# A change to a kernel

A Trainium2 kernel in Tile. Each change is traced through the code before it is run; then its result is given, and at the end why.

## The inputs

From the reference program:

~~~python
D_MODEL = 1024
BATCH = 1
SEQ = 1024
DEPTH = 2
HEAD_DIM = 64
NSA_HEADS = 8
NSA_KV_HEADS = 2
CMP_LEN = 32
CMP_STRIDE = 16
SEL_LEN = 64
SEL_TOPK = 16
NSA_WINDOW = 512
SWA_HEADS = 8
SWA_KV_HEADS = 2
SWA_WINDOW = 128
Q_BLOCK = 128
MLSTM_HEADS = 4
MLSTM_QK_DIM = 128
MLSTM_V_DIM = 256
MLSTM_CHUNK = 64
CONV_WIDTH = 4
FFN_HIDDEN = -(-8 * D_MODEL // (3 * 256)) * 256
RMS_EPS = 1e-6
NEG_INF = -1e30
FORCE_SCORE = 1e9
NSA_REP = NSA_HEADS // NSA_KV_HEADS
SWA_REP = SWA_HEADS // SWA_KV_HEADS
AB_SPLITS = (NSA_HEADS * HEAD_DIM,) + (NSA_KV_HEADS * HEAD_DIM,) * 6 + (NSA_HEADS * 3, SWA_HEADS * HEAD_DIM, SWA_KV_HEADS * HEAD_DIM, SWA_KV_HEADS * HEAD_DIM)
AB_IN = sum(AB_SPLITS)
AB_MIX = (NSA_HEADS + SWA_HEADS) * HEAD_DIM
C_SPLITS = (2 * MLSTM_HEADS * MLSTM_QK_DIM, MLSTM_HEADS * MLSTM_V_DIM, MLSTM_HEADS * MLSTM_V_DIM, MLSTM_HEADS, MLSTM_HEADS)
C_IN = sum(C_SPLITS)
C_MIX = MLSTM_HEADS * MLSTM_V_DIM
kernel_name = 'nsa_swasink_mlstm_hybrid'
~~~

The reference program's inputs, by name, type and shape:

~~~text
x: float32 [1, 1024, 1024]
norm_mix: float32 [2, 1024]
norm_ffn: float32 [2, 1024]
ffn_w_gate: float32 [2, 1024, 2816]
ffn_w_up: float32 [2, 1024, 2816]
ffn_w_down: float32 [2, 2816, 1024]
ab_w_in: float32 [1, 1024, 2072]
ab_gate_bias: float32 [1, 24]
nsa_pos_k: float32 [1, 32, 64]
nsa_pos_v: float32 [1, 32, 64]
nsa_cmp_k_w1: float32 [1, 2048, 64]
nsa_cmp_k_w2: float32 [1, 64, 64]
nsa_cmp_v_w1: float32 [1, 2048, 64]
nsa_cmp_v_w2: float32 [1, 64, 64]
swa_sinks: float32 [1, 8]
ab_w_out: float32 [1, 1024, 1024]
c_w_in: float32 [1, 1024, 3080]
c_conv_w: float32 [1, 4, 1024]
c_conv_b: float32 [1, 1024]
c_igate_bias: float32 [1, 4]
c_fgate_bias: float32 [1, 4]
c_w_out: float32 [1, 1024, 1024]
final_norm: float32 [1024]
~~~

## The kernel

This version passes the check below. Parts that the changes do not touch are left out, as marked.

~~~python
import numpy as np
import concourse.bass as bass
import concourse.tile as tile
from concourse import mybir
from concourse.masks import make_identity
from itertools import chain
F32 = mybir.dt.float32
F32R = mybir.dt.float32r
AF = mybir.ActivationFunctionType
OP = mybir.AluOpType
AX = mybir.AxisListType
PSUM = bass.MemoryType.PSUM
D, T, P, H5 = 1024, 1024, 128, 512
NC = D // P
FFN = 2816
NEG = -1e30
EPS = 1e-6
ORDER = (3, 2, 1, 0)
PAGES = {"h": 16, "k": 20, "w": 12, "f": 16, "q": 8}
PAGE = 520
EB = 12
OX = ((0, 0), (0, 0), (0, 1), (0, 1))
class Net:
    def __init__(self, tc, a, out):
        self.tc, self.nc, self.a, self.out = tc, tc.nc, a, out
        self.attn = False
        self.hq = [None, None]
        self.xq = {}
    def page(self, tag, name, dt=F32, w=H5):
        return self.pg.tile([P, PAGE], dt, name=name, tag=tag, bufs=PAGES[tag])[:, :w]
    def pair(self, tag, name):
        return self.page(tag, name, F32R), self.page(tag, name, F32R)
    def resid(self, hf, c):
        if c % 4 == 0:
            self.hq[hf] = self.pg.tile([P, 4, PAGE], F32, name="r", tag="r", bufs=4)
        return self.hq[hf][:, c % 4, :H5]
    def acc(self, name="acc"):
        if self.attn == "sinks":
            return self.ps.tile([P, H5], F32, name=name, tag="pb", bufs=3)
        if self.attn:
            return self.ps.tile([P, H5], F32, name=name, tag="pa", bufs=2)
        return self.ps.tile([P, H5], F32, name=name, tag="acc", bufs=3)
    def tmp_ps(self, name="tp"):
        if self.attn:
            return self.ps.tile([P, H5], F32, name=name, tag="T", bufs=2)
        return self.ps.tile([P, H5], F32, name=name, tag="tp", bufs=3)
    def setup(self, ctx):
        tc, nc = self.tc, self.nc
        self.cst = ctx.enter_context(tc.tile_pool(name="cst", bufs=1))
        self.wp = ctx.enter_context(tc.tile_pool(name="wp", bufs=2))
        self.pg = ctx.enter_context(tc.tile_pool(name="pg", bufs=1))
        self.sm = ctx.enter_context(tc.tile_pool(name="sm", bufs=4))
        self.ps = ctx.enter_context(tc.tile_pool(name="ps", bufs=4, space=PSUM))
        self.dr = ctx.enter_context(tc.tile_pool(name="dr", bufs=1, space=bass.MemoryType.DRAM))
    def consts(self):
        nc, a = self.nc, self.a
        c = self.cst.tile([P, 5 * PAGE], F32, name="consts")
# ... lines 58 to 64 left out
        rows = self.wp.tile([80, P], F32, name="vrows", tag="vrows", bufs=1)
# ... lines 66 to 75 left out
    def flat(ap):
        n = 1
        for s in ap.shape:
            n *= s
        return bass.AP(tensor=ap.tensor, offset=ap.offset, ap=[[1, n]])
    def v(self, name, i):
        c = self.col[name] + i
        return self.vec[:, c:c + 1]
    def hi_copy(self, out, in_, eng="pool"):
        nc = self.nc
        if eng == "pool":
            nc.gpsimd.tensor_scalar(out, in_, 1.0, 0.0, op0=OP.mult, op1=OP.add)
        elif eng == "act":
            nc.scalar.copy(out, in_)
        else:
            nc.vector.tensor_copy(out, in_)
    def lo_sub(self, out, in_, hi):
        self.nc.vector.tensor_tensor(out, in_, hi.bitcast(F32), op=OP.subtract)
    def parts(self, x, tag, eng, to=None):
        hi, lo = to or self.pair(tag, "hi")
        self.hi_copy(hi, x, eng)
        self.lo_sub(lo, x, hi)
        return hi, lo
    def load_raw(self, src, kc=8):
        st = self.raw_w()
        st = st.rearrange("p k n -> p (k n)").rearrange("p (k n) -> p k n", k=kc)
        self.last_raw = self.nc.sync.dma_start(st, src.rearrange("(k p) n -> p k n", p=P))
        return st
    def load_w(self, src, kc, width=256):
        nc = self.nc
        st = self.raw_w()
        self.last_w = nc.sync.dma_start(st[:, :kc, :width], src.rearrange("(k p) n -> p k n", p=P))
        return [st[:, :kc, i:min(i + P, width)] for i in range(0, width, P)]
    def raw_w(self):
        t = self.wp.tile([P, 4 * PAGE], F32, name="ws", tag="ws")
        return t[:, :2048].rearrange("p (k n) -> p k n", k=8)
    def both_w(self):
        t = self.wp.tile([P, 4 * PAGE], F32R, name="whl", tag="whl")
        return t[:, :2048].rearrange("p (i k n) -> p i k n", i=2, k=8)
    def small_w(self):
        t = self.wp.tile([P, 2 * PAGE], F32R, name="wh", tag="wh", bufs=4)
        return t[:, :1024].rearrange("p (i k n) -> p i k n", i=2, k=4)
# ... lines 118 to 130 left out
    def product(self, ps, w, xs, start=True, stop=True):
        nc = self.nc
        n = len(xs)
        for k, (xh, xl) in enumerate(xs):
            nc.tensor.matmul(ps, w[:, 0, k], xh, start=(start and k == 0), stop=False)
            nc.tensor.matmul(ps, w[:, 0, k], xl, start=False, stop=False)
            nc.tensor.matmul(ps, w[:, 1, k], xh, start=False, stop=(stop and k == n - 1))
    def product_steps(self, ps, w, xs):
        for k in range(0, len(xs), 2):
            for i in (k, k + 1):
                xh, xl = xs[i]
                self.nc.tensor.matmul(ps, w[:, 0, i], xh, start=i == 0, stop=False)
                self.nc.tensor.matmul(ps, w[:, 0, i], xl, start=False, stop=False)
                self.nc.tensor.matmul(ps, w[:, 1, i], xh, start=False, stop=i == len(xs) - 1)
            if k + 2 < len(xs):
                yield
    def load_narrow(self, cols, width):
        nc = self.nc
        st = self.raw_w()
        nc.vector.memset(st[:, :, :width], 0.0)
        for src, c in cols:
            nc.sync.dma_start(st[:, :, c:c + src.shape[1]], src.rearrange("(k p) n -> p k n", p=P))
        w = self.both_w()
        hi = w[:, 0, :, 0:width]
        self.hi_copy(hi, st[:, :, :width], "act")
        self.lo_sub(w[:, 0, :, width:2 * width], st[:, :, :width], hi)
        return w[:, 0, :, 0:2 * width]
    def narrow(self, w, hf, out, n, page):
        nc = self.nc
        width = w.shape[2] // 2
        ps = self.tmp_ps()
        for k, (xh, xl) in enumerate(self.xs[hf]):
            nc.tensor.matmul(ps[:2 * width], w[:, k], xh, start=k == 0, stop=False)
            nc.tensor.matmul(ps[:2 * width], w[:, k], xl, start=False, stop=k == NC - 1)
        rb = self.rb(hf)
        nc.vector.tensor_tensor(page, ps[width:width + n], rb[width:width + n], op=OP.mult)
        nc.vector.tensor_tensor(out, ps[:n], rb[:n], op=OP.mult)
        nc.vector.tensor_add(out, out, page)
    def norm_begin(self):
        self.xs = [[None] * NC for _ in range(2)]
        self.sq = [None, None]
    def rsqrt(self, out, ss):
        nc = self.nc
        nc.vector.tensor_scalar(ss, ss, 1.0 / D, EPS, op0=OP.mult, op1=OP.add)
        nc.scalar.activation(out, ss, AF.Ln)
        nc.scalar.activation(out, out, AF.Exp, scale=-0.5)
        nc.vector.tensor_mul(ss, ss, out)
        nc.vector.scalar_tensor_tensor(ss, ss, -0.5, out, op0=OP.mult, op1=OP.mult)
        nc.vector.scalar_tensor_tensor(out, ss, 1.5, out, op0=OP.add, op1=OP.mult)
    def norm_chunk(self, h, hf, c, gname, gi):
        self.norm_parts(h, hf, c, gname, gi)
        self.square(h, hf)
    def norm_parts(self, h, hf, c, gname, gi):
        nc = self.nc
        g = self.v(gname, gi * NC + c)
        xh, xl = self.xpair(hf)
        self.last_parts = nc.gpsimd.tensor_scalar(xh, h, g, 0.0, op0=OP.mult, op1=OP.add)
        nc.vector.scalar_tensor_tensor(xl, h, g, xh.bitcast(F32), op0=OP.mult, op1=OP.subtract)
        self.xs[hf][c] = (xh, xl)
    def square(self, h, hf):
        nc = self.nc
        if self.sq[hf] is None:
            self.sq[hf] = self.rms[hf]
            nc.scalar.activation(self.sq[hf], h, AF.Square)
        else:
            t = self.page("w", "sqt")
            nc.scalar.activation(t, h, AF.Square)
            nc.vector.tensor_add(self.sq[hf], self.sq[hf], t)
    def norm_end(self):
        self.rbs = [None, None]
    def rb(self, hf):
        if self.rbs[hf] is None:
            nc = self.nc
            p = self.acc("nrm") if self.attn else self.ps.tile([P, H5], F32, name="nrm", tag="ts", bufs=3)
# ... lines 205 to 215 left out
    def times_r(self, out, ps, hf, scale=1.0):
        nc = self.nc
        if scale == 1.0:
            nc.vector.tensor_tensor(out, ps, self.rb(hf), op=OP.mult)
        else:
            nc.vector.scalar_tensor_tensor(out, ps, scale, self.rb(hf), op0=OP.mult, op1=OP.mult)
# ... lines 222 to 225 left out
        def load(hf, i):
            for j in range(4):
                t = self.xt[hf, i, j] = self.page("k", "xt", w=H5)
                nc.sync.dma_start(t, x[hf * H5 + j * P:hf * H5 + (j + 1) * P, i * H5:(i + 1) * H5])
# ... lines 230 to 239 left out
    def begin(self):
        nc, xt = self.nc, self.xt
        self.hs = self.dr.tile([22, P, T], F32, name="hs")
        self.spill = self.dr.tile([NC, P, T], F32, name="spill")
        self.sd = self.dr.tile([11, P, 4, H5], F32, name="sd")
        self.xs = [[None] * NC for _ in range(2)]
        self.rbs = []
        for hf in range(2):
            ss = self.sm.tile([P, 4, 2], F32, name="ss", bufs=1)
# ... lines 249 to 259 left out
            r = self.sm.tile([P, 2, 4], F32, name="r1", bufs=1)
# ... lines 261 to 268 left out
            nc.scalar.copy(rb, p)
            self.rbs.append(rb)
    def attn_consts(self):
        nc, a = self.nc, self.a
        misc = self.misc = self.at.tile([P, 4 * PAGE], F32, name="misc")
        self.misc2 = self.small[:, 0:131]
        self.kvc = self.at.tile([P, 2 * PAGE], F32R, name="kvc")[:, :3 * P]
# ... lines 276 to 291 left out
    def xpair(self, key):
        t = self.xq.pop(key, None)
        if t is None:
            t = self.xq[key] = self.pg.tile([P, 4, PAGE], F32R, name="x", tag="oh" if key == "oh" else "x",
                                              bufs=4 if key == "oh" else 8)
            return t[:, 0, :H5], t[:, 1, :H5]
        return t[:, 2, :H5], t[:, 3, :H5]
    def oxpair(self, hf, i):
        if i == 0:
            self.oq[hf] = self.pg.tile([P, 4, PAGE], F32R, name="ox", tag="ox", bufs=6)
        return self.oq[hf][:, 2 * i, :H5], self.oq[hf][:, 2 * i + 1, :H5]
    def four(self):
        t = self.pg.tile([P, 4, PAGE], F32, name="m", tag="m", bufs=4)
        return [t[:, i, :H5] for i in range(4)]
    def kv_page(self, br, g, i):
        if (br, g) not in self.kv:
            self.kv[br, g] = self.pg.tile([P, 4, PAGE], F32R, name="kv", tag="kv", bufs=6)
        return self.kv[br, g][:, i, :H5]
    def build_k(self, kf, br, hf):
        nc = self.nc
        for g in range(2):
            k = self.kv_page(br, g, hf)
            s, o = slice(64 * g, 64 * g + 64), slice(64 - 64 * g, 128 - 64 * g)
            self.hi_copy(k[s], kf[s], "act")
            self.lo_sub(k[o], kf[s], k[s])
            self.K[br, g, hf] = k
    def build_v(self, vf, br, hf):
        nc = self.nc
        p = self.tmp_ps()
        for j in range(4):
            nc.tensor.transpose(p[:, j * P:(j + 1) * P], vf[:, j * P:(j + 1) * P], self.ident)
        pv = p.rearrange("p (j g d) -> p j g d", j=4, g=2)
        for g in range(2):
            vt = self.kv_page(br, g, 2 + hf)
            vv = vt.rearrange("p (j h d) -> p j h d", j=4, h=2)
            nc.scalar.copy(vv[:, :, 0], pv[:, :, g])
            nc.vector.tensor_tensor(vv[:, :, 1], pv[:, :, g], vv[:, :, 0].bitcast(F32), op=OP.subtract)
            self.V[br, g, hf] = vt
    def ab_in(self):
# ... lines 331 to 333 left out
        self.qs = self.dr.tile([2, 2, H5, T], F32, name="qs")
        self.kvs = {}
        QA, KC, VC, KS, VS, KW, VW, G, QB, KB, VB = (0, 512, 640, 768, 896, 1024, 1152, 1280, 1304, 1816, 1944)
        def q_tile(kind, mt):
            def f(ps, hf):
                q = self.page("w", "qf")
                self.times_r(q, ps, hf, 0.125)
                qh, ql = self.parts(q, "w", "act")
                for i, t in enumerate((qh, ql)):
                    nc.sync.dma_start(self.qs[kind, i, mt * P:(mt + 1) * P, hf * H5:(hf + 1) * H5], t.bitcast(F32))
            return f
        def k_tile(br):
            def f(ps, hf):
                kf = self.page("w", "kf")
                self.times_r(kf, ps, hf)
                self.build_k(kf, br, hf)
            return f
        def v_tile(br):
            def f(ps, hf):
                vf = self.page("w", "vf")
                self.times_r(vf, ps, hf)
                self.build_v(vf, br, hf)
            return f
        def c_tile(kv):
            def f(ps, hf):
                if hf == 0:
                    self.kvs[kv] = self.at.tile([P, 1040], F32, name="kvs", bufs=1)
                for g in range(2):
                    s = slice(64 * g, 64 * g + 64)
                    for q in range(2):
                        nc.vector.tensor_tensor(self.kvs[kv][64 * q:64 * q + 64, g * H5 + hf * 256:g * H5 + (hf + 1) * 256],
                                                ps[s, q::2], self.rb(hf)[s, q::2], op=OP.mult)
                if hf:
                    self.compress(kv)
            return f
        def g_part():
            w = self.load_narrow([(w_in[:, G:G + 24], 0)], 32)
            for hf in range(2):
# ... lines 372 to 379 left out
                nc.vector.tensor_scalar(self.ig[:, hf * 4:hf * 4 + 4].rearrange("p a b -> p (a b)"), p[:, :96],
                                        1.0, None, op0=OP.add)
                yield
        def part(c0, fs):
            ws = self.w_first if c0 == KB else self.load_w(w_in[:, c0:c0 + 256], NC)
            order = [(0, 0), (1, 0), (0, 1), (1, 1)] if c0 == KB else [(0, 0), (0, 1), (1, 0), (1, 1)]
            sw = {}
            for i, hf in order:
                if i not in sw:
                    sw[i] = self.split_w(ws[i])
                ps = self.acc()
                yield from self.product_steps(ps, sw[i], self.xs[hf])
                fs[i](ps, hf)
                yield
        first = [(KB, [k_tile(2), v_tile(2)]), (QB, [q_tile(1, 0), q_tile(1, 1)])]
        second = [(QB + 256, [q_tile(1, 2), q_tile(1, 3)]), (KC, [c_tile(0), c_tile(1)]),
                  (KS, [k_tile(0), v_tile(0)]), (KW, [k_tile(1), v_tile(1)]), (QA, [q_tile(0, 0), q_tile(0, 1)])]
        third = [(QA + 256, [q_tile(0, 2), q_tile(0, 3)])]
        first, second, third = [[part(*x) for x in xs] for xs in (first, second, third)]
        return chain(first[0], g_part(), first[1]), chain(*second), chain(*third)
    def log_sigmoid(self, out, z):
        nc = self.nc
        n = z.shape[0]
        t = self.page("w", "lst")[0:n, 0:z.shape[1]]
        nc.vector.scalar_tensor_tensor(t, z, -1.0, z, op0=OP.mult, op1=OP.min)
        nc.scalar.activation(t, t, AF.Exp)
        nc.scalar.activation(t, t, AF.Ln, bias=1.0)
        nc.vector.scalar_tensor_tensor(out, z, 0.0, t, op0=OP.min, op1=OP.subtract)
    def compress(self, kv):
# ... lines 409 to 429 left out
        nc.scalar.activation(s, ps[:64, :P], AF.Silu, bias=bias)
        po = self.tmp_ps()
        if kv == 0:
            nc.tensor.matmul(po[:64, :P], w2, s, start=True, stop=True)
        for g in range(2):
            if kv == 0:
                c = slice(64 * g, 64 * g + nb)
                k = self.kvc[:, 64 * g:64 * g + 64]
                nc.vector.memset(k.bitcast(F32), 0.0)
                nc.scalar.copy(k[0:64, :nb], po[:64, c])
                nc.vector.tensor_tensor(k[64:128, :nb], po[:64, c], k[0:64, :nb].bitcast(F32), op=OP.subtract)
                self.Kc[g] = k
            else:
                c = slice(64 * g, 64 * g + 64)
                nc.tensor.matmul(po[:nb, c], s[:, 64 * g:64 * g + nb], w2, start=True, stop=True)
                vt = self.kvc[:, P + P * g:2 * P + P * g]
                nc.vector.memset(vt.bitcast(F32), 0.0)
                nc.scalar.copy(vt[:nb, 0:64], po[:nb, c])
                nc.vector.tensor_tensor(vt[:nb, 64:128], po[:nb, c], vt[:nb, 0:64].bitcast(F32), op=OP.subtract)
                self.Vc[g] = vt
    def load_q(self, kind, g, n):
        nc = self.nc
        q = self.pg.tile([P, 2, PAGE], F32R, name="qa", tag="qa", bufs=4)
        qa, qb = q[:, 0, :H5], q[:, 1, :H5]
        for i, t in enumerate((qa, qb)):
            src = self.qs[kind, i, 256 * g:256 * g + 256, n * P:(n + 1) * P].rearrange("(r d) q -> d r q", d=64)
            for k in range(2):
                self.last_q = nc.sync.dma_start(t[64 * k:64 * k + 64].bitcast(F32).rearrange("d (r q) -> d r q", r=4), src)
        return qa, qb
    def key_parts(self, br, g, lo, hi):
        out, at = [], 0
        while lo <= hi:
            hf = lo // 4
            e = min(hi, hf * 4 + 3)
            out.append((self.K[br, g, hf][:, (lo % 4) * P:(e % 4 + 1) * P], at))
            at += (e - lo + 1) * P
            lo = e + 1
        return out
    def units(self, kind, g, n):
        def vals(br, first):
            return [self.V[br, g, j // 4][:, (j % 4) * P:(j % 4 + 1) * P] for j in range(first, n + 1)]
        mks, mkw = (m.rearrange("p a b -> p (a b)") for m in (self.mks, self.mkw))
        if kind == 0:
            first = max(0, n - 4)
            w, ww = (n + 1) * P, (n + 1 - first) * P
            return [(0, [(self.Kc[g], 0)], 64, self.mkc[:, 56 - 8 * n:120 - 8 * n], [self.Vc[g]]),
                    (1, self.key_parts(0, g, 0, n), w, mks[:, 1024 - w:], vals(0, 0)),
                    (2, self.key_parts(1, g, first, n), ww, mkw if n >= 4 else mks[:, 1024 - ww:], vals(1, first))]
        first = max(0, n - 1)
        w = (n + 1 - first) * P
        return [(3, self.key_parts(2, g, first, n), w, self.mkw[:, 0:5:4] if n else self.mkw[:, 4], vals(2, first))]
    def pinned(self, ins):
        return self.tc.keep_in_program_order(ins)
    def scores(self, q, unit, g, n):
        nc = self.nc
        br, parts, w, mask, _ = unit
        qa, qb = q
        st = self.sm.tile([P, 4, 4], F32, name="st", bufs=6)
        es = []
        two = br < 3 and n >= 4
        def tile():
            if two:
                return self.ps.tile([P, 2 * H5], F32, name="S", bufs=2)
            return self.ps.tile([P, H5], F32, name="S1", bufs=3)
        def products(p, at, r):
            for k, c in parts:
                for i, qq in enumerate((qa, qb)):
                    nc.tensor.matmul(p[:, at + c:at + c + k.shape[1]], qq[:, r * P:(r + 1) * P], k,
                                     start=i == 0, stop=i == 1, skip_group_check=True)
        nm, l = st[:, 0], st[:, 1]
        if br == 0:
            p = tile()
            for r in range(4):
                products(p, 64 * r, r)
            yield st, es
            s = p[:, :256].rearrange("p (r k) -> p r k", r=4)
            nc.vector.tensor_tensor(s, s, mask[:, None, :].to_broadcast([P, 4, 64]), op=OP.add)
            nc.vector.tensor_reduce(nm, s, AX.X, OP.max, negate=True)
            if n == 0:
                nc.vector.tensor_scalar(nm, nm, 1e20, None, op0=OP.min)
            ec = self.page("w", "ec", w=256).rearrange("p (r k) -> p r k", r=4)
            for r in range(4):
                nc.scalar.activation(ec[:, r], s[:, r], AF.Exp, bias=nm[:, r:r + 1], accum_out=l[:, r:r + 1])
                es.append(ec[:, r])
            yield st, es
            return
        at = max(0, n - 4) * P if br == 2 and two else 0
        per = 2 if w <= 256 else 1
        ss = []
        for r in range(4):
            if r % per == 0:
                p = tile()
            c = at + r % per * 256
            products(p, c, r)
            s = p[:, c:c + w]
            sv = s.rearrange("p (a b) -> p a b", a=mask.shape[1]) if len(mask.shape) == 3 else s
            nc.vector.tensor_tensor_reduce(sv, sv, mask, -1.0, 1e20, OP.add, OP.min, nm[:, r:r + 1])
            ss.append(s)
            if br < 3:
                if g == 0 and n < 4:
                    if r % per == 0:
                        e2 = self.page("k", "e")
                    e = e2[:, r % per * 256:r % per * 256 + w]
                else:
                    e = self.pg.tile([P, 2 * PAGE], F32, name="e", tag="e", bufs=EB)[:, :w]
                nc.scalar.activation(e, s, AF.Exp, bias=nm[:, r:r + 1], scale=-1.0, accum_out=l[:, r:r + 1])
                es.append(e)
            yield st, es
        if br == 3:
            nc.vector.tensor_tensor(nm, nm, self.sink[:, 1, 4 * g:4 * g + 4], op=OP.min)
            for r in range(4):
# ... lines 541 to 543 left out
                nc.scalar.activation(e, ss[r], AF.Exp, bias=nm[:, r:r + 1], scale=-1.0, accum_out=l[:, r:r + 1])
                es.append(e)
            yield st, es
    def weights(self, unit, g, n, st, es):
        nc = self.nc
        br, _, w, _, _ = unit
        nm, l, t, f = (st[:, i] for i in range(4))
        if br == 3:
            nc.vector.tensor_tensor(t, nm, self.sink[:, 0, 4 * g:4 * g + 4], op=OP.add)
            nc.scalar.activation(t, t, AF.Exp)
            nc.vector.tensor_tensor(t, t, l, op=OP.add)
        else:
            ig = self.ig[:, n, g * 12:(g + 1) * 12].rearrange("p (r b) -> p b r", b=3)[:, br]
            if n == 0:
                nc.vector.scalar_tensor_tensor(t, l, 0.5, ig, op0=OP.max, op1=OP.mult)
            else:
                nc.vector.tensor_tensor(t, l, ig, op=OP.mult)
        nc.vector.reciprocal(f, t)
        for r in range(4):
            self.last_scale = nc.gpsimd.tensor_scalar(es[r][:, :w], es[r][:, :w], f[:, r:r + 1], 0.0, op0=OP.mult, op1=OP.add)
    def values(self, unit, es, po, first, last):
        nc = self.nc
        br, _, w, _, vals = unit
        n = min(P, w)
        late = None
        def products(j, v, eh, el):
            self.pinned(nc.tensor.matmul(po, v[:n], eh[:n], start=first and j == 0, stop=False))
            self.pinned(nc.tensor.matmul(po, v[:n], el[:n], start=False, stop=last and j == len(vals) - 1))
        for j, v in enumerate(vals):
            tp = self.tmp_ps("T")
            for r in range(4):
                t = nc.tensor.transpose(tp[:n, r * P:(r + 1) * P], es[r][:, j * P:j * P + n], self.ident)
                if r == 0:
                    self.pinned(t)
            eh, el = self.pair("k", "eh")
            nc.scalar.copy(eh[:n], tp[:n])
            nc.vector.tensor_tensor(el[:n], tp[:n], eh[:n].bitcast(F32), op=OP.subtract)
            if late:
                products(*late)
            late = j, v, eh, el
            yield
        yield lambda: products(*late)
    def outputs(self, kind, g, n, po):
        nc = self.nc
        t = self.page("w", "ot")
        o = self.page("w", "o", F32R)
        nc.scalar.copy(o[0:64], po[0:64])
        nc.vector.tensor_tensor(t[64:128], po[0:64], o[0:64].bitcast(F32), op=OP.subtract)
        nc.vector.tensor_tensor(o[64:128], po[64:128], t[64:128], op=OP.add)
        r0 = (kind * 8 + 4 * g) * 64
        for i in range(2):
            nc.sync.dma_start(self.os[i, r0:r0 + 256, n * P:(n + 1) * P].rearrange("(r d) q -> d r q", d=64),
                              o[64 * i:64 * i + 64].bitcast(F32).rearrange("d (r q) -> d r q", r=4))
    def blocks(self, todo):
        work, pos = [], []
        for i, b in enumerate(todo):
            sizes = [1, b[2] + 1, min(b[2], 4) + 1] if b[0] == 0 else [min(b[2], 1) + 1]
            for k, size in enumerate(sizes):
                work.append((b, k, k == len(sizes) - 1))
                pos.append((i + sum(sizes[:k]) / sum(sizes), size / sum(sizes)))
        pos += [(len(todo) + i, 1) for i in range(2)]
        qs, done, late = {}, [], None
        def ahead(i):
            if i < len(todo):
                qs[todo[i]] = self.load_q(*todo[i])
        ahead(0)
        ahead(1)
        for i in range(len(work) + 2):
            tiles, sc = iter(()), iter(())
            per = 1
            if i > 1:
                b, k, last = work[i - 2]
                unit = done[i - 2][2]
                if k == 0:
                    po = self.acc("po")
                tiles = self.values(unit, done[i - 2][1], po, k == 0, last)
                per = -(-len(unit[4]) // 4)
            if i < len(work):
                b, j, _ = work[i]
                if j == 0:
                    ahead(todo.index(b) + 2)
                    us = self.units(*b)
                sc = self.scores(qs[b], us[j], b[1], b[2])
            if 0 < i <= len(work):
                st, es, u = done[i - 1]
                self.weights(u, work[i - 1][0][1], work[i - 1][0][2], st, es)
            res, end = None, None
            self.attn = "sinks" if pos[i][0] < 24 else "nsa"
            for r in range(5):
                res = next(sc, res)
                if r == 0 and late:
                    late()
                    late = None
                for k in range(per):
                    x = next(tiles, None)
                    if callable(x):
                        end = x
                    yield pos[i][0] + pos[i][1] * (r * per + k + 1) / (5 * per)
            for x in tiles:
                if callable(x):
                    end = x
            for res in sc:
                pass
            if i < len(work):
                done.append((*res, us[j]))
            if end:
                def late(end=end, args=work[i - 2][0], po=po, last=work[i - 2][2]):
                    end()
                    if last:
                        self.outputs(*args, po)
        late()
    def mixer_ab(self):
        nc, tc = self.nc, self.tc
        self.Kc, self.Vc = {}, {}
        self.attn = "sinks"
        with tc.tile_pool(name="at", bufs=1) as self.at:
            self.attn_consts()
            self.os = self.dr.tile([2, 1024, T], F32, name="os")
            first, second, third = self.ab_in()
            for _ in first:
                pass
            self.h = [[None] * NC for _ in range(2)]
            todo = [(1, g, n) for g in range(2) for n in range(8)]
            todo += [(0, 0, n) for n in range(4)] + [(0, 1, n) for n in range(4)]
            todo += [(0, g, n) for n in range(4, 8) for g in range(2)]
            def squares(steps):
                for done in steps:
                    if done:
                        if done[0] == 0:
                            self.norm_begin()
                            self.norm_end()
                        self.square(self.h[0][done[0]], 0)
                    yield
                self.rb(0)
                yield
            def parts():
                for c in range(NC):
                    with self.tc.issue_after(self.last_scale.ins):
                        self.norm_parts(self.h[0][c], 0, c, "nf", 0)
                    yield
            beside = [(0.0, 0.0, 13.6, 80, second), (14.0, 14.0, 17.8, 16, third),
                      (18.0, 18.6, 26.4, 32, self.ab_out(range(4, 8), (0, 1))),
                      (26.9, 27.8, 31.0, 17, squares(self.ab_out(range(0, 4), (0,)))),
                      (31.8, 32.4, 33.9, 9, self.ab_out(range(0, 2), (1,))), (32.4, 32.4, 33.9, 8, parts())]
            done = [0] * len(beside)
            for at in self.blocks(todo):
                for i, (load, start, end, steps, gen) in enumerate(beside):
                    want = max(steps * (at - start) / (end - start), at >= load)
                    while done[i] < want and next(gen, self) is not self:
                        done[i] += 1
            for _ in chain(*(x[4] for x in beside)):
                pass
            self.attn = False
            last = self.ab_out(range(2, 4), (1,))
            next(last)
            head = self.ffn_head(0)
            next(head)
            self.B = {}
            for step in last:
                if step:
                    self.square(self.h[1][step[0]], 1)
            self.rb(1)
            for hf in range(2):
                self.park(hf)
            self.scaled(0, 1)
            next(head)
            self.scaled(0, 0)
    def ab_out(self, chunks, hfs):
        nc = self.nc
        w_out = self.a["ab_w_out"][0]
        c0, n = chunks[0], len(chunks)
        xs = {hf: [] for hf in hfs}
        for hf in hfs:
            for c in chunks:
                t = self.xpair("oh")
                with self.behind():
                    for i in range(2):
                        nc.sync.dma_start(t[i].bitcast(F32), self.os[i, c * P:(c + 1) * P, hf * H5:(hf + 1) * H5])
                xs[hf].append(t)
        yield
        for c2 in range(4):
            ws = self.load_w(w_out[P * c0:P * (c0 + n), c2 * 256:(c2 + 1) * 256], n)
            for i in range(2):
                c = c2 * 2 + i
                w = self.split_w(ws[i])
                for hf in hfs:
                    if c0 == 4:
                        h = self.h[hf][c] = self.resid(hf, c)
                        with self.behind():
                            nc.sync.dma_start(h, self.spill[c][:, hf * H5:(hf + 1) * H5])
                    h = self.h[hf][c]
                    ps = self.acc()
                    yield from self.product_steps(ps, w, xs[hf])
                    nc.vector.tensor_add(h, h, ps)
                    yield c, hf
    def behind(self):
        return self.tc.issue_after(self.last_q.ins)
# ... lines 741 to 761 left out
    def hid_out(self, u, m, hf):
        return self.nc.sync.dma_start(self.hs[m][:, hf * H5:(hf + 1) * H5], u)
    def gated(self, wg, wu, hf, m):
        nc = self.nc
        pg = self.acc("pg")
        self.product(pg, wg, self.xs[hf])
        self.rb(hf)
        pu = self.acc("pu")
        self.product(pu, wu, self.xs[hf])
        g = self.page("w", "g")
        self.times_r(g, pg, hf)
        self.silu = nc.scalar.activation(g, g, AF.Silu)
        u = self.page("w", "u")
# ... lines 775 to 777 left out
    def ffn_head(self, layer):
        for i in range(2):
            w = [self.split_w(self.load_w(self.a[f"ffn_w_{n}"][layer][:, i * P:(i + 1) * P], NC, P)[0]) for n in ("gate", "up")]
            self.gated(*w, 0, i)
            yield
    def operand(self, name, j, x):
        if j % 2 == 0:
            t = self.pg.tile([P, 4, PAGE], F32R, name="y", tag="y", bufs=16)
            self.B.setdefault(name, [])
            self.B[name] += [(t[:, i, :H5], t[:, i + 1, :H5]) for i in (0, 2)]
        hi, lo = self.B[name][j]
        self.hi_copy(hi, x, "act")
        self.lo_sub(lo, x, hi)
    def scaled(self, layer, hf):
        for k in range(2):
            for j in range(4):
                x = self.h[hf][4 * k + j]
                self.nc.vector.scalar_tensor_tensor(x, x, self.v("nf", layer * NC + 4 * k + j), self.rb(hf),
                                                    op0=OP.mult, op1=OP.mult)
                if hf or k == 0:
                    self.operand(f"B{k + 1}{hf + 1}", j, x)
# ... lines 799 to 816 left out
    def half_parts(self, w):
        t = self.small_w()
        self.hi_copy(t[:, 0], w, "act")
        self.lo_sub(t[:, 1], w, t[:, 0])
        return t
    def half_products(self, ps, w, x, first=True, last=True, t=None):
        nc = self.nc
        if t is None:
            t = self.half_parts(w)
        for k, (xh, xl) in enumerate(x):
            nc.tensor.matmul(ps, t[:, 0, k], xh, start=first and k == 0, stop=False, skip_group_check=True)
            nc.tensor.matmul(ps, t[:, 0, k], xl, start=False, stop=False, skip_group_check=True)
            nc.tensor.matmul(ps, t[:, 1, k], xh, start=False, stop=last and k == 3, skip_group_check=True)
    def wino(self, st, out, between=None):
        nc = self.nc
        a11, a12, a21, a22 = (st[:, 4 * k:4 * k + 4, P * m:P * m + P] for m in range(2) for k in range(2))
        def pair():
            t = self.pg.tile([P, 2, PAGE], F32, name="s", tag="s", bufs=3)
            return [t[:, i, :H5].rearrange("p (k m) -> p k m", k=4) for i in range(2)]
        def combine(t, x, y, op):
            nc.vector.tensor_tensor(t, x, y, op=op)
        def bank():
            return self.ps.tile([P, H5], F32, name="wb", bufs=6)
        def prod(ps, w, n, first=True, t=None):
            self.half_products(ps, w, self.B[n], first, t=t)
        t = [None] * 4
        if between:
            t[0] = self.half_parts(a11)
        s1, s2 = pair()
        combine(s1, a21, a22, OP.add)
        combine(s2, s1, a11, OP.subtract)
# ... lines 848 to 860 left out
        out(0, 0, a, c11)
        s3, s4 = pair()
        combine(s3, a11, a21, OP.subtract)
        prod(b, s3, "T3", False)
# ... lines 865 to 876 left out
    def gated2(self, wg, wu, m, between=None):
        nc = self.nc
        sts = [self.load_raw(w) for w in (wg, wu)]
        def gate(i, hf, c, to):
            self.silu = nc.scalar.activation(to, c, AF.Silu)
        def up(i, hf, c, to):
            nc.vector.tensor_mul(to, g[i][hf], c)
            t = self.hid_out(to, m + i, hf)
            if (i, hf) == (0, 0):
                self.first_up = t
        g = self.wino(sts[0], gate, between)
        self.wino(sts[1], up)
    def gated_rest(self, wg, wu):
        nc = self.nc
        sts = [self.load_raw(w) for w in (wg, wu)]
        for i in range(2):
            p = []
            for st in sts:
                p.append(self.acc("pr"))
                for k in range(2):
                    self.half_products(p[-1], st[:, 4 * k:4 * k + 4, P * i:P * i + P], self.B[f"B{k + 1}2"], k == 0, k == 1)
# ... lines 898 to 901 left out
    def park(self, hf):
        for c in range(NC):
            self.nc.sync.dma_start(self.spill[c][:, hf * H5:(hf + 1) * H5], self.h[hf][c])
    def ffn(self, layer, last, head=False):
        nc, a = self.nc, self.a
        wg, wu, wd = (a[f"ffn_w_{n}"][layer] for n in ("gate", "up", "down"))
        if not head:
            if last:
                self.park_tokens()
            else:
# ... lines 912 to 914 left out
            steps = self.ffn_head(layer)
            next(steps)
            self.scaled(layer, 1)
            next(steps)
            self.scaled(layer, 0)
        self.gated_rest(wg[:, :2 * P], wu[:, :2 * P])
        for m in range(2, 22, 2):
            self.gated2(wg[:, m * P:(m + 2) * P], wu[:, m * P:(m + 2) * P], m, self.sums if m == 2 else None)
            for k in (m // 2 - 1, 10)[:1 + (m == 18)]:
                self.weight_sums(wd, k)
        if last:
            with self.tc.issue_after(self.silu.ins):
                nc.scalar.preload_act_table_set("natural_log_exp_and_others")
        else:
            self.norm_begin()
        self.down(wd, layer, last)
        self.norm_end()
    def park_tokens(self):
        nc = self.nc
        self.tokens = self.dr.tile([T, D], F32, name="tokens")
        for n in range(8):
            for i in range(2):
                p = self.tmp_ps()
                for q in range(4):
                    nc.tensor.transpose(p[:, q * P:(q + 1) * P], self.h[n // 4][i * 4 + q][:, n % 4 * P:(n % 4 + 1) * P],
                                        self.ident)
                t = self.page("w", "ht")
                nc.scalar.copy(t, p)
                nc.sync.dma_start(self.tokens[n * P:(n + 1) * P, i * H5:(i + 1) * H5], t)
    def weight_sums(self, wd, k):
        nc = self.nc
        st = self.raw_w().rearrange("p (j a) b -> p j (a b)", j=2)
        nc.sync.dma_start(st, wd.rearrange("(j k p) n -> k p j n", j=2, p=P)[k])
        a11, a21, a12, a22 = (st[:, j, m * H5:(m + 1) * H5] for j in range(2) for m in range(2))
        t = self.pg.tile([P, 4, PAGE], F32, name="m", tag="m", bufs=4)
        s1, s2, s3, s4 = (t[:, i, :H5] for i in range(4))
        nc.vector.tensor_add(s1, a21, a22)
        nc.vector.tensor_sub(s2, s1, a11)
        nc.vector.tensor_sub(s3, a11, a21)
        nc.vector.tensor_sub(s4, a12, s2)
        nc.sync.dma_start(self.sd[k], t[:, :, :H5])
    def down_block(self, k, hf):
        out = []
        for i in range(0, 11, 4):
            n = min(4, 11 - i)
            t = self.pg.tile([P, 4, PAGE], F32, name="hb", tag="hb", bufs=12)
            nc = self.nc
            with self.tc.issue_after(self.first_up.ins):
                self.last_hb = nc.sync.dma_start(t[:, :n, :H5], self.hs[11 * k + i:11 * k + i + n, :, hf * H5:(hf + 1) * H5]
                                                 .rearrange("k p t -> p k t"))
            out.append(t)
        return out
    def down_product(self, ps, a, b, last, first, end):
        nc = self.nc
        xo, wo = {}, {}
        def mm(i, k):
            s = slice(i * P, i * P + P)
            (xh, xl), (wh, wl) = xo[k], wo[k]
            if last:
                parts = (xh[:, s], wh), (xl[:, s], wh), (xh[:, s], wl)
            else:
                parts = (wh[:, s], xh), (wh[:, s], xl), (wl[:, s], xh)
            for q, (l, r) in enumerate(parts):
                nc.tensor.matmul(ps[i], l, r, start=first and k == 0 and q == 0, stop=end and k == 10 and q == 2,
                                 skip_group_check=True)
        for k in range(0, 11, 2):
# ... lines 981 to 985 left out
            for src, to, tag, eng in ((b(k, n), xo, "xo", "act"), (st[:, k % 4:k % 4 + n], wo, "wo", "pool")):
                t = self.pg.tile([P, 4, PAGE], F32R, name=tag, tag=tag, bufs=3)
# ... lines 988 to 1000 left out
    def down(self, wd, layer, last):
        nc = self.nc
        add, sub = nc.vector.tensor_add, nc.vector.tensor_sub
        def rows(k, m):
            return lambda i, n: wd[k * 1408 + i * P:k * 1408 + (i + n) * P, m * H5:(m + 1) * H5].rearrange("(k p) d -> p k d", p=P)
        def sums(i):
            return lambda k, n: self.sd[k:k + n, :, i].rearrange("k p d -> p k d")
        def raw(b):
            return lambda k, n: b[k // 4][:, k % 4:k % 4 + n, :H5]
        def diff(out, x, y):
            def f(k, n):
                o, p, q = (raw(b)(k, n) for b in (out, x, y))
                sub(o, p, q)
                return o
            return f
        def bank():
            return [self.ps.tile([P, H5], F32, name="dn", bufs=8) for _ in range(4)]
        if last:
            f = self.a["final_norm"]
            fin = self.rms
            ss = self.sm.tile([P, 8, 4], F32, name="fs", bufs=1)
        h = {}
        def residual(m, hf):
            with self.tc.issue_after(self.last_dn.ins):
                if last:
                    t = self.pg.tile([P, 4, PAGE], F32, name="ht", tag="ht", bufs=4)
                    src = self.tokens[hf * H5:(hf + 1) * H5, m * H5:(m + 1) * H5].rearrange("(i p) d -> p i d", p=P)
                else:
                    t = self.pg.tile([P, 4, PAGE], F32, name="r", tag="r", bufs=4)
                    src = self.spill[4 * m:4 * m + 4, :, hf * H5:(hf + 1) * H5].rearrange("c p t -> p c t")
                nc.sync.dma_start(t[:, :, :H5], src)
            h[m, hf] = [t[:, i, :H5] for i in range(4)]
            return h[m, hf]
        def done(m, hf, i):
            x = h[m, hf][i]
            if last:
                n = hf * 4 + i
                nc.scalar.activation(self.page("w", "sqf"), x, AF.Square, accum_out=ss[:, n, m:m + 1])
                if (m, hf) in ((0, 1), (1, 0)):
                    self.final(n, (h[0, hf][i], h[1, hf][i]), ss[:, n], fin)
            else:
                c = 4 * m + i
                nc.sync.dma_start(self.spill[c][:, hf * H5:(hf + 1) * H5], x)
                self.norm_chunk(x, hf, c, "nm", layer + 1)
# ... lines 1045 to 1086 left out
    def final(self, n, h, ss, fin):
        nc = self.nc
        nc.vector.tensor_add(ss[:, 2:3], ss[:, 0:1], ss[:, 1:2])
        self.rsqrt(ss[:, 3:4], ss[:, 2:3])
        for i in range(2):
            if i or n < 4:
                nc.vector.scalar_tensor_tensor(h[i], h[i], ss[:, 3:4], fin[i], op0=OP.mult, op1=OP.mult)
            else:
                nc.scalar.activation(h[i], h[i], AF.Copy, scale=ss[:, 3:4])
                nc.gpsimd.tensor_tensor(h[i], h[i], fin[i], op=OP.mult)
            nc.sync.dma_start(self.out[0, n * P:(n + 1) * P, i * H5:(i + 1) * H5], h[i])
    def mixer_c(self):
        with self.tc.tile_pool(name="ml", bufs=1) as self.ml:
            self.c_body()
        self.mix_out(self.a["c_w_out"][0], 1, self.ox)
    def c_gates(self):
# ... lines 1103 to 1105 left out
        ml = lambda shape, name: self.ml.tile(shape, F32, name=name)
# ... lines 1107 to 1171 left out
        self.Md = self.dr.tile([32, P], F32, name="Md")
# ... lines 1173 to 1180 left out
        for i, _ in enumerate(self.c_in(0)):
# ... lines 1182 to 1192 left out
        for _ in self.c_og(3):
            pass
    def c_in(self, h):
# ... lines 1196 to 1201 left out
        for i in range(2):
# ... lines 1203 to 1205 left out
            for hf in range(2):
# ... lines 1207 to 1213 left out
                if i == 0 and hf == 0:
                    qk = self.pg.tile([P, 4, PAGE], F32, name="qk", tag="qk", bufs=2)
# ... lines 1216 to 1227 left out
        va4 = self.pg.tile([P, 4, PAGE], F32, name="va", tag="va", bufs=2)
# ... lines 1229 to 1248 left out
    def c_rec(self, h):
        nc = self.nc
        C = self.C[:, h % 2 * 258:h % 2 * 258 + 257]
        for hf in range(2):
            rec = self.pg.tile([P, 4, PAGE], F32, name="rec", tag="rec", bufs=2)
# ... lines 1254 to 1276 left out
            for j in range(4):
# ... lines 1278 to 1283 left out
                pn = self.ps.tile([P, H5], F32, name="pn", tag="ts", bufs=3)[:, :257]
                nc.tensor.matmul(pn, e[:, s], va, start=True, stop=True)
                if n:
                    pi = self.ps.tile([P, H5], F32, name="pi", tag="ts", bufs=3)[:, :257]
# ... lines 1288 to 1299 left out
                den = self.sm.tile([P, 2], F32, name="den")
# ... lines 1301 to 1307 left out
            for i in range(2):
# ... lines 1309 to 1311 left out
                if i == 0 and hf == 0:
                    o4 = self.pg.tile([P, 4, PAGE], F32, name="o", tag="o", bufs=3)
                o = self.o[2 * h + i, hf] = o4[:, 2 * i + hf, :H5]
                nc.scalar.copy(o, p)
    def c_og(self, h):
        nc = self.nc
        ws = self.load_w(self.a["c_w_in"][0][:, 2048 + h * 256:2048 + (h + 1) * 256], NC)
        for i in range(2):
            w = self.split_w(ws[i])
            c = 2 * h + i
            for hf in range(2):
                ps = self.acc()
                self.product(ps, w, self.xs[hf])
                if i == 0 and hf == 0:
                    og4 = self.pg.tile([P, 4, PAGE], F32, name="og", tag="og", bufs=1)
# ... lines 1327 to 1333 left out
    def run(self):
        from contextlib import ExitStack
        with ExitStack() as ctx:
            self.setup(ctx)
            self.loads()
            self.begin()
            self.mixer_ab()
            self.ffn(0, False, True)
            self.mixer_c()
            self.ffn(1, True)
_INS = ["x", "norm_mix", "norm_ffn", "ffn_w_gate", "ffn_w_up", "ffn_w_down", "ab_w_in", "ab_gate_bias", "nsa_pos_k",
        "nsa_pos_v", "nsa_cmp_k_w1", "nsa_cmp_k_w2", "nsa_cmp_v_w1", "nsa_cmp_v_w2", "swa_sinks", "ab_w_out", "c_w_in",
        "c_conv_w", "c_conv_b", "c_igate_bias", "c_fgate_bias", "c_w_out", "final_norm"]
def kernel(**inputs):
# ... lines 1348 to 1350 left out
    arrays, args = {}, {}
    for name in _INS:
        x = np.ascontiguousarray(inputs[name])
        arrays[f"in_{name}"] = x
        args[name] = nc.dram_tensor(f"in_{name}", x.shape, mybir.dt.from_np(x.dtype), kind="ExternalInput").ap()
    out = nc.dram_tensor("out", (1, T, D), F32, kind="ExternalOutput").ap()
# ... lines 1357 to 1361 left out
~~~

## The check

Each version is built for the chip and then run in the instruction-level simulator with its race detector on. The run must end, and the outputs must be finite and agree with the reference within bounds. A version can fail by a data race, a semaphore race, a deadlock, NaN or inf, wrong values, a read of memory that it has not written, or a refusal by the build. The simulator fills memory that was never written with NaN and refuses most reads of bytes that still belong to an earlier tile. Tile gives a tile its slot at its first write; tiles of one tag take their slots in the order in which the code first writes them, while other ready work may be reordered; a deadlock over slots is found when the kernel is built.

## Change 1, to the kernel above

~~~diff
--- before.py
+++ after.py
@@ -507,7 +507,7 @@
             nc.vector.tensor_reduce(nm, s, AX.X, OP.max, negate=True)
             if n == 0:
                 nc.vector.tensor_scalar(nm, nm, 1e20, None, op0=OP.min)
-            ec = self.page("w", "ec", w=256).rearrange("p (r k) -> p r k", r=4)
+            ec = self.pg.tile([P, 2 * PAGE], F32, name="ec", tag="e", bufs=EB)[:, :256].rearrange("p (r k) -> p r k", r=4)
             for r in range(4):
                 nc.scalar.activation(ec[:, r], s[:, r], AF.Exp, bias=nm[:, r:r + 1], accum_out=l[:, r:r + 1])
                 es.append(ec[:, r])
@@ -561,32 +561,33 @@
         nc.vector.reciprocal(f, t)
         for r in range(4):
             self.last_scale = nc.gpsimd.tensor_scalar(es[r][:, :w], es[r][:, :w], f[:, r:r + 1], 0.0, op0=OP.mult, op1=OP.add)
-    def values(self, unit, es, po, first, last):
+    def values(self, unit, es, po, first, last, pending, after):
         nc = self.nc
         br, _, w, _, vals = unit
         n = min(P, w)
-        late = None
         def products(j, v, eh, el):
             self.pinned(nc.tensor.matmul(po, v[:n], eh[:n], start=first and j == 0, stop=False))
             self.pinned(nc.tensor.matmul(po, v[:n], el[:n], start=False, stop=last and j == len(vals) - 1))
+            if last and j == len(vals) - 1:
+                after()
         for j, v in enumerate(vals):
             tp = self.tmp_ps("T")
             for r in range(4):
                 t = nc.tensor.transpose(tp[:n, r * P:(r + 1) * P], es[r][:, j * P:j * P + n], self.ident)
                 if r == 0:
                     self.pinned(t)
-            eh, el = self.pair("k", "eh")
+            t = self.pg.tile([P, 2, PAGE], F32R, name="eh", tag="eh", bufs=6)
+            eh, el = t[:, 0, :H5], t[:, 1, :H5]
             nc.scalar.copy(eh[:n], tp[:n])
             nc.vector.tensor_tensor(el[:n], tp[:n], eh[:n].bitcast(F32), op=OP.subtract)
-            if late:
-                products(*late)
-            late = j, v, eh, el
+            pending.append(lambda j=j, v=v, eh=eh, el=el: products(j, v, eh, el))
+            if len(pending) > 2:
+                pending.pop(0)()
             yield
-        yield lambda: products(*late)
     def outputs(self, kind, g, n, po):
         nc = self.nc
-        t = self.page("w", "ot")
-        o = self.page("w", "o", F32R)
+        t = self.pg.tile([P, 2, PAGE], F32R, name="ot", tag="eh", bufs=6)
+        o, t = t[:, 0, :H5], t[:, 1, :H5].bitcast(F32)
         nc.scalar.copy(o[0:64], po[0:64])
         nc.vector.tensor_tensor(t[64:128], po[0:64], o[0:64].bitcast(F32), op=OP.subtract)
         nc.vector.tensor_tensor(o[64:128], po[64:128], t[64:128], op=OP.add)
@@ -602,7 +603,7 @@
                 work.append((b, k, k == len(sizes) - 1))
                 pos.append((i + sum(sizes[:k]) / sum(sizes), size / sum(sizes)))
         pos += [(len(todo) + i, 1) for i in range(2)]
-        qs, done, late = {}, [], None
+        qs, done, pending = {}, [], []
         def ahead(i):
             if i < len(todo):
                 qs[todo[i]] = self.load_q(*todo[i])
@@ -616,7 +617,7 @@
                 unit = done[i - 2][2]
                 if k == 0:
                     po = self.acc("po")
-                tiles = self.values(unit, done[i - 2][1], po, k == 0, last)
+                tiles = self.values(unit, done[i - 2][1], po, k == 0, last, pending, lambda b=b, po=po: self.outputs(*b, po))
                 per = -(-len(unit[4]) // 4)
             if i < len(work):
                 b, j, _ = work[i]
@@ -627,31 +628,21 @@
             if 0 < i <= len(work):
                 st, es, u = done[i - 1]
                 self.weights(u, work[i - 1][0][1], work[i - 1][0][2], st, es)
-            res, end = None, None
+            res = None
             self.attn = "sinks" if pos[i][0] < 24 else "nsa"
             for r in range(5):
                 res = next(sc, res)
-                if r == 0 and late:
-                    late()
-                    late = None
                 for k in range(per):
-                    x = next(tiles, None)
-                    if callable(x):
-                        end = x
+                    next(tiles, None)
                     yield pos[i][0] + pos[i][1] * (r * per + k + 1) / (5 * per)
-            for x in tiles:
-                if callable(x):
-                    end = x
+            for _ in tiles:
+                pass
             for res in sc:
                 pass
             if i < len(work):
                 done.append((*res, us[j]))
-            if end:
-                def late(end=end, args=work[i - 2][0], po=po, last=work[i - 2][2]):
-                    end()
-                    if last:
-                        self.outputs(*args, po)
-        late()
+        for late in pending:
+            late()
     def mixer_ab(self):
         nc, tc = self.nc, self.tc
         self.Kc, self.Vc = {}, {}
@@ -684,7 +675,7 @@
             beside = [(0.0, 0.0, 13.6, 80, second), (14.0, 14.0, 17.8, 16, third),
                       (18.0, 18.6, 26.4, 32, self.ab_out(range(4, 8), (0, 1))),
                       (26.9, 27.8, 31.0, 17, squares(self.ab_out(range(0, 4), (0,)))),
-                      (31.8, 32.4, 33.9, 9, self.ab_out(range(0, 2), (1,))), (32.4, 32.4, 33.9, 8, parts())]
+                      (32.0, 32.4, 33.9, 9, self.ab_out(range(0, 2), (1,))), (32.4, 32.4, 33.9, 8, parts())]
             done = [0] * len(beside)
             for at in self.blocks(todo):
                 for i, (load, start, end, steps, gen) in enumerate(beside):
~~~

### Trace

1. The diff, hunk by hunk.
 - `scores`, br 0: `ec` moves from tag "w" to tag "e" (`[P, 2 * PAGE]`, `EB` = 12 slots), sliced to 256 columns.
 - `values`: the local `late` becomes a list `pending` shared by all units. The operand pair moves from two "k" pages to one tile of the new tag "eh" (6 slots of 4160 bytes). Products run when `len(pending) > 2`, and `after()` follows the last product of a block.
 - `outputs`: `o` and `t` move from tag "w" to the two halves of an "eh" tile.
 - `blocks`: `late` is removed, `outputs` is passed as `after`, and `pending` is drained after the loop.
 - `mixer_ab`: the load threshold of `self.ab_out(range(0, 2), (1,))` goes from 31.8 to 32.0.

2. `ec` in tag "e". The writer is `nc.scalar.activation(ec[:, r], ...)`, which fills 64 columns for each of four r, all 256. `weights` scales `es[r][:, :w]` with w = 64, and `values` transposes n = min(128, 64) = 64 columns. Every byte read is written under the new name.
 Slots: a block with n at least 4 uses 1 + 4 + 4 "e" tiles, and the units in flight are works i, i-1 and i-2, so at most 9 are live against 12. No cycle arises from the slot count.

3. The "eh" pair. `eh` is F32R and is written by `nc.scalar.copy(eh[:n], tp[:n])`. `el` is written by the subtract on VectorE, with one PSUM operand and one SBUF operand. The Trainium skill's PSUM page allows one PSUM tensor input for such an instruction, so this is legal. For n = 64 only rows 0 to 63 are written, and `v[:n]`, `eh[:n]` read only those.
 Live tiles: two in `pending` plus the new one make three, and `outputs` adds one. That is 4 of 6 slots.

4. Does the lambda bind the right values? `pending.append(lambda j=j, v=v, eh=eh, el=el: ...)` binds the loop names. `products` closes over `po`, `first`, `last`, `vals`, `n` and `after` of its own generator call, so a closure that outlives its unit keeps its own `po`. The `after` lambda binds `b=b, po=po`. The inner `t` is rebound after the transposes; `products` does not use it.

5. `outputs` operands. `o` is half 0 and `t` is half 1 bitcast to F32. The writes go to `o[0:64]`, `t[64:128]`, then `o[64:128]`, and both stores read only `o`. All 128 rows of `o` are written before the stores. Legal and complete.

6. `po` slots. The queue is FIFO, so the old block's last product and its `outputs` are emitted before the first product of the next `po`. Between blocks 23 and 24 the old "pb" tile lives a few tiles longer, while "pa" may hold one `ab_out` accumulator. Banks there: 1 + 2 (T) + 4 (S) + 1 = 8, which fits.

7. SBUF room. "eh" adds 6 x 4160 = 24960 bytes while "k" and "w" have less demand with unchanged caps. The tag sizes of "pg" added over all phases exceed a partition many times over, so they do not form a static total. No sum can be formed from these lines, and the question stays open.

8. When is `outputs` of a block emitted now? Previously `late()` ran at r = 0 of the next iteration. Now the last product of a block waits until two further tiles have been appended. The consumers are the loads in `ab_out`, which read `self.os[i, c * P:(c + 1) * P, hf * H5:(hf + 1) * H5]`. Tile draws dependencies from traced order, so each such load must be traced after the store of those bytes. Each threshold is therefore tested.

9. Load at 18.0, chunks 4 to 7: these are kind 1 rows, whose last block is index 15. Its final product is followed by many tiles of blocks 16 and 17, so it is closed. Load at 26.9, chunks 0 to 3, hf 0: n below 4, last block index 23. Block 24 u0 appends one tile and u1 five more, so `outputs` is traced well before 26.9. Closed.

10. Load at 32.0, chunks 0 and 1, hf 1: rows 0 to 255, columns 512 to 1023. These are kind 0, g = 0, n = 4 to 7. `todo` has 16 + 4 + 4 + 8 = 32 entries: index 30 is (0, 0, 7) and index 31 is (0, 1, 7). Block 30 writes rows 0 to 255, columns 896 to 1023.
 For n = 7, `sizes` = [1, 8, 5], sum 14. Let w be the work index of block 30 u2.
 - Iteration w+2 (scores of block 31 u1) runs the values of block 30 u2: 5 tiles. Tiles 4 and 5 remain in `pending`.
 - Iteration w+3 (scores of block 31 u2) runs the values of block 31 u0: `[self.Vc[g]]`, one tile. It pops tile 4. Tile 5, which carries `after()`, remains.
 - Iteration w+4 (`pos` = (32, 1)) runs block 31 u1: its first tile pops tile 5 and traces `outputs` of block 30. The first yield there is at 32 + 1/10 = 32.1, as `per` = 2.

11. Does the load come before w+4? In w+3, `pos[i]` = (31 + 9/14, 5/14) and `per` = 1. The yields are 31.714, 31.786, 31.857, 31.929 and, at r = 4, 31 + 9/14 + (5/14) * 5 / 5 = 32.
 Floating point: spacing just below 32 is 2^-48. 9/14 leaves a remainder of 1/7 of that spacing, so 31 + 9/14 is rounded down by 1/7 of a step; adding 5/14 gives 32 less 1/7 step, which rounds to exactly 32.0. `at >= load` is then true.
 With start 32.4 the other term is 9 * (-0.4) / 1.5 = -2.4, so `want` is True, that is 1. `done[i] < want` holds with 0, and `next(gen, self)` runs `ab_out` up to its first bare `yield`, which is after every load.

12. Finding. At that moment `outputs` of block 30 is still in `pending`. The loads of `self.os[i, c * P:..., 512:1024]` for c = 0, 1 are traced before the only store to columns 896 to 1023 of rows 0 to 255. The store is thus ordered after the read, as an overwrite. `behind()` only places the loads after the last q load and adds no tie to `outputs`. The old code traced that store at r = 0 of w+3, by 31.714, ahead of 31.8.

13. Remaining place: `ab_out(range(2, 4), (1,))` after the loop follows `for late in pending: late()`, since `blocks` is exhausted first. Closed.

14. Weighing. Slots, operands and closures hold; SBUF room stays open. The early load is certain on every schedule because traced order fixes it: `os` columns of block 30 are read before any instruction has written them. In the simulator the scratch is NaN there. The forecast is a read of never-written memory, with NaN as its symptom.

Verdict before the run: it reads memory that it has not written, or goes out of bounds (chance of passing: 7 in 100).

### Result

The version produced NaN or inf.

~~~text
NonfiniteError: os_375 has 16384 nan elements, 25%
~~~

## Trying a fix

Steps 10 to 12 found this. In `os_375`, 16384 elements are 128 rows by 128 columns, 25% of one 128 by 512 load: columns 896 to 1023. The load must be traced after the `outputs` of block 30, so its threshold must exceed 32.0.

~~~diff
--- before.py
+++ after.py
@@ -676,5 +676,5 @@
                       (18.0, 18.6, 26.4, 32, self.ab_out(range(4, 8), (0, 1))),
                       (26.9, 27.8, 31.0, 17, squares(self.ab_out(range(0, 4), (0,)))),
-                      (32.0, 32.4, 33.9, 9, self.ab_out(range(0, 2), (1,))), (32.4, 32.4, 33.9, 8, parts())]
+                      (32.05, 32.4, 33.9, 9, self.ab_out(range(0, 2), (1,))), (32.4, 32.4, 33.9, 8, parts())]
             done = [0] * len(beside)
             for at in self.blocks(todo):
~~~

The yield at 32.0 no longer starts the load. The next is at 32.1, after the first tile of block 31 u1 has popped the product that carries `after()`, so both stores of block 30 are traced first. Later steps still begin at 32.4, and no tile or slot is added. The remaining risk is a second fault hidden behind the NaN, perhaps in left-out code; it weighs little. Chance of passing: 88 in 100.

The patched version passed the check.

The run confirms that the later threshold removes the NaN; it was not run on a chip. The patch cures the fault: both stores are now traced before the load, without undoing any delayed product. It starts the load one yield later than change 1 did. "Later steps still begin at 32.4" is loose: the first step has made `done` 1, and `9 * (at - 32.4) / 1.5` first exceeds 1 at the yield at 32.6, where the second step of this `ab_out` runs with either threshold. "so its threshold must exceed 32.0" holds only while `pending` is popped as now; running its products sooner would also serve. The other thresholds remain hand-set.

## Why change 1 failed

The deciding rule comes from the code together with Tile's tracking of dependencies in traced order: a read traced first cannot wait for a later store. Before the change, `late()` at r == 0 traced the store ahead of the load's threshold. The result on a chip would be at risk too: the load would take whatever the DRAM scratch held, and its product with `ab_w_out` would be added to the residual of tokens 896 to 1023 (not run).

The trace in hindsight. The forecast of a failure and its cause were right; the verdict's label is a read of unwritten memory, and the check reported the NaN that step 14 gave as its symptom. Steps 10 to 12 decided it, and they hold. Step 9's "many tiles" is only four by the yield at 18.0, where two suffice. The passing run settles step 7: the patched version keeps the "eh" tag and was built, so space was no fault there. Step 7's "many times over" is loose: the printed "pg" tags and caps add to 919360 bytes, about four partitions of 224 KiB. Steps 10 to 12 rest on printed lines alone, and the trace named no second fault.

To carry over. When a change moves the point at which a store, or a load that reads its bytes, is traced, find where each such load is now first traced, and check that the store is traced before it; where a hand-set threshold starts the load, recompute the first yield at which it fires, including exact equality.
